# A change to a kernel

A Trainium2 kernel in raw Bass for eight cores. Each change is traced through the code before it is run; then its result is given, and at the end why.

## The inputs

From the reference program:

~~~python
D_MODEL = 1024
BATCH = 1
SEQ = 1024
DEPTH = 1
CHUNK = 64
CONV_DIM = 512
CONV_GROUPS = 8
CONV_WIDTH = 31
N_HEADS = 8
N_KV_HEADS = 2
HEAD_DIM = 64
GQA = N_HEADS // N_KV_HEADS
Q_DIM = N_HEADS * HEAD_DIM
KV_DIM = N_KV_HEADS * HEAD_DIM
MIX_DIM = CONV_DIM + Q_DIM
IN_DIM = 2 * CONV_DIM + Q_DIM + 2 * KV_DIM
WINDOW = 128
WINDOW_CHUNKS = WINDOW // CHUNK
BAND = WINDOW_CHUNKS * CHUNK
D_FF = 2816
N_SUB = 3
RES_WEIGHTS = (0.5, 1.0, 0.5)
EPS = 1e-6
NEG_INF = -1e30
kernel_name = "hymba_conformer_swa_sink_alibi_macaron"
_drawn_inputs = setup_inputs
def setup_inputs(seed: int = 0) -> dict:
    key = jax.random.key(seed)
    ks = jax.random.split(key, 20)
    f32 = jnp.float32
    def nrm(k, shape, fan_in):
        return jax.random.normal(k, shape, f32) * (fan_in ** -0.5)
    return {
        "x": jax.random.normal(ks[0], (BATCH, SEQ, D_MODEL), f32),
        "c": jax.random.normal(ks[1], (BATCH, D_MODEL), f32),
        "ada_w": nrm(ks[2], (DEPTH, D_MODEL, 3 * N_SUB * D_MODEL), D_MODEL),
        "ada_b": 0.01 * jax.random.normal(ks[3], (DEPTH, 3 * N_SUB * D_MODEL), f32),
        "norm_pre": 1.0 + 0.01 * jax.random.normal(ks[4], (DEPTH, N_SUB, D_MODEL), f32),
        "norm_post": 1.0 + 0.01 * jax.random.normal(ks[5], (DEPTH, N_SUB, D_MODEL), f32),
        "ffn1_w_gate": nrm(ks[6], (DEPTH, D_MODEL, D_FF), D_MODEL),
        "ffn1_w_up": nrm(ks[7], (DEPTH, D_MODEL, D_FF), D_MODEL),
        "ffn1_w_down": nrm(ks[8], (DEPTH, D_FF, D_MODEL), D_FF),
        "ffn2_w_gate": nrm(ks[9], (DEPTH, D_MODEL, D_FF), D_MODEL),
        "ffn2_w_up": nrm(ks[10], (DEPTH, D_MODEL, D_FF), D_MODEL),
        "ffn2_w_down": nrm(ks[11], (DEPTH, D_FF, D_MODEL), D_FF),
        "mix_w_in": nrm(ks[12], (DEPTH, D_MODEL, IN_DIM), D_MODEL),
        "conv_w": nrm(ks[13], (DEPTH, CONV_WIDTH, 1, CONV_DIM), CONV_WIDTH),
        "conv_b": 0.01 * jax.random.normal(ks[14], (DEPTH, CONV_DIM), f32),
        "conv_ln_g": 1.0 + 0.01 * jax.random.normal(ks[15], (DEPTH, CONV_DIM), f32),
        "conv_ln_b": 0.01 * jax.random.normal(ks[16], (DEPTH, CONV_DIM), f32),
        "attn_sinks": jax.random.normal(ks[17], (DEPTH, N_HEADS), f32),
        "mix_w_out": nrm(ks[18], (DEPTH, MIX_DIM, D_MODEL), MIX_DIM),
    }
def setup_inputs(seed=0):
    import zlib
    import numpy as np
    out = dict(_drawn_inputs(seed))
    spreads = {}
    factors = {'ada_b': 4.024,
     'norm_pre': 7.872,
     'norm_post': 8.0,
     'conv_b': 64.0,
     'conv_ln_g': 64.0,
     'conv_ln_b': 64.0,
     'attn_sinks': 8.0}
    for name, (base, spread) in spreads.items():
        noise = np.random.default_rng([zlib.crc32(name.encode()), seed]).standard_normal(out[name].shape)
        drawn = base * np.exp(spread * noise) if base else spread * noise
        out[name] = __import__('jax').numpy.asarray(drawn.astype(out[name].dtype))
    for name, factor in factors.items():
        out[name] = (out[name] * factor).astype(out[name].dtype)
    return out
~~~

## The kernel

This version passes the check below. Parts that the changes do not touch are left out, as marked.

~~~python
import numpy as np
import concourse.bass as bass
import concourse.mybir as mybir
from contextlib import ExitStack
from itertools import islice
from concourse.bass_utils import run_bass_kernel_spmd
F32, F32R = mybir.dt.float32, mybir.dt.float32r
ALU, ACT, AX = mybir.AluOpType, mybir.ActivationFunctionType, mybir.AxisListType
N_CORES = 8
P = 128
SEQ, D = 1024, 1024
KT = D // P
OWN = SEQ // N_CORES
CH = 64
HALO = CH
FF = 2816
NF = FF // P
NU = FF // (2 * P)
CONV, TAPS = 512, 31
CT = CONV // P
NH, HD = 8, 64
# ... lines 22 to 25 left out
BLK = 2048
RAW = 8
WS = 5
TOK = (HALO + OWN, HALO + OWN, OWN)
# ... lines 30 to 36 left out
TILES = ([("q", 0), ("q", 1)] + [(t, j) for j in range(CT) for t in "ba"] + [("k", 0), ("v", 0)]
         + [("q", 2), ("q", 3)])
NT = len(TILES)
GLU = 2 + 2 * CT
NEAR = CH // 2
DIAGS = 19
ADA = KT // 2
ROW_MODS = {0: (0, 1, 2, 3), 5: (0, 1, 2, 3), 6: (2, 3), 7: (2, 3), 8: (0, 1, 2, 3)}
PAIR = 2 * P
def ada_blocks(*mods):
    return [("ada", ADA * m + n) for m in mods for n in range(ADA)]
# ... lines 48 to 55 stand in the diff
        return [("g2", f + 1, half) for half in range(2) if f + 1 < NU] + [("dn", 1, f)]
# ... lines 57 to 67 stand in the diff
OUT_ORDER = (2, 3, 0, 1)
# ... lines 69 to 81 stand in the diff
WEIGHTS = [b for b in STREAM if b[0] not in ("ada", "in", "out")]
WN = {b: n for n, b in enumerate(WEIGHTS)}
# ... lines 84 to 86 left out
EARLY = ("g2", 1, 0)
# ... lines 88 to 96 stand in the diff
        if b in IN_PLACE:
# ... lines 98 to 112 left out
def build_program():
# ... lines 114 to 124 left out
    def sb(name, shape, dt=F32):
        return ctx.enter_context(nc.sbuf_tensor(name, shape, dt))
    def sem(name):
        return ctx.enter_context(nc.semaphore(name))
    with ctx:
# ... lines 130 to 136 left out
        x_own, x_halo = sb("x_own_sb", [P, D]), sb("x_halo_sb", [P, D])
# ... lines 138 to 140 left out
        gate_h, yh = ybuf[:, D // 2:D], ybuf[:, 0:D // 2]
# ... lines 142 to 144 left out
        gate_b = sb("gate_b", [P, D])
# ... lines 146 to 154 left out
        hf = hf_buf[:, :].rearrange("p (n t) -> p n t", n=2)
# ... lines 156 to 170 left out
        ident, ones, fold = sb("ident", [P, P]), sb("ones", [P, P]), sb("fold", [P, P])
# ... lines 172 to 174 left out
        amul, gcol = sb("amul", [P, 3, KT]), sb("gcol", [P, 3, KT])
# ... lines 176 to 182 left out
        pgu = ctx.enter_context(nc.psum_tensor("pgu", [P, 4 * 512], F32))
        py = ctx.enter_context(nc.psum_tensor("py", [P, D], F32))
        ph = ctx.enter_context(nc.psum_tensor("ph", [P, D], F32))
        def bank(n):
            return pgu[:, n * 512:(n + 1) * 512]
        def h_view(s):
            return h[:, 0:KT * 2 * TOK[s]].rearrange("p (k c) -> p k c", k=KT)
        T = TOK[0]
# ... lines 191 to 203 left out
        s_view = sbuf_s[:, :].rearrange("p (i k) -> p i k", i=NH)
# ... lines 205 to 215 stand in the diff
        c_in, cols_in, x_in, xh_in = sem("c_in"), sem("cols_in"), sem("x_in"), sem("xh_in")
        y_out = sem("y_out")
        const_r, dist_r, iota_r, lnh_r = sem("const_r"), sem("dist_r"), sem("iota_r"), sem("lnh_r")
        c_mm, thc_r, silu_r = sem("c_mm"), sem("thc_r"), sem("silu_r")
        thcol_r, silucol_r = sem("thcol_r"), sem("silucol_r")
        row_mm, row_r, col_mm, grp_r = sem("row_mm"), sem("row_r"), sem("col_mm"), sem("grp_r")
# ... lines 222 to 228 stand in the diff
        act1_hi_r, act1_lo_r = sem("act1_hi_r"), sem("act1_lo_r")
        half_r, mean0_r = sem("half_r"), sem("mean0_r")
        gB_r, uB_r, th_r = sem("gB_r"), sem("uB_r"), sem("th_r")
        g_sum, sg_r, u_sum, a_r = sem("g_sum"), sem("sg_r"), sem("u_sum"), sem("a_r")
        th2_r, sg2_r, a2_r, a2_mm, act2_hi_r, act2_lo_r = (
            sem("th2_r"), sem("sg2_r"), sem("a2_r"), sem("a2_mm"), sem("act2_hi_r"), sem("act2_lo_r"))
        gdiag_r, gb_mm, gb_r = sem("gdiag_r"), sem("gb_mm"), sem("gb_r")
        hsq_r, hs_mm, gh_r, fold_r = sem("hsq_r"), sem("hs_mm"), sem("gh_r"), sem("fold_r")
        x1_r, x1h_r = sem("x1_r"), sem("x1h_r")
# ... lines 238 to 242 left out
        s_mm, s_r, mx_r, p_r, pn_r = sem("s_mm"), sem("s_r"), sem("mx_r"), sem("p_r"), sem("pn_r")
        pT_mm, pTa_r, pTv_r, o_mm = sem("pT_mm"), sem("pTa_r"), sem("pTv_r"), sem("o_mm")
# ... lines 245 to 248 left out
        act_self, dve_self, pool_self = sem("act_self"), sem("dve_self"), sem("pool_self")
# ... lines 250 to 270 left out
            return raw[:, slot, :], raw_in[slot], 16 * (turn + 1)
# ... lines 272 to 278 stand in the diff
            return py[:, half * 512:half * 512 + 4 * HALO]
# ... lines 280 to 292 left out
        def used(b):
            if b[0] == "gu":
                return up_mm, b[1] + 1
# ... lines 296 to 302 stand in the diff
                n = OUT_ORDER.index(b[1])
                return (py_mm, 4) if 2 * n + 2 == KT else (out_mm, 2 * n + 2)
            return proj_mm, 2 * b[1] + 2
        def split_at(b):
            return WN[b] + 1 + min(WN[b] + 1, len(HALVED))
# ... lines 308 to 314 stand in the diff
        @block.sync
        def _(sp):
            sp.dma_start(c_row[:, :], c_d).then_inc(c_in, 16)
            sp.dma_start(cols[:, :], cols_d).then_inc(cols_in, 16)
# ... lines 319 to 322 left out
            for b in STREAM:
# ... lines 324 to 330 left out
                elif old[0] == "ada":
                    sp.wait_ge(ada_used, 2 * (DVE_ADAS.index(old) + 1))
                elif old[:2] == ("dn", 0) or old[0] in ("in", "out"):
                    sp.wait_ge(*used(old))
                else:
# ... lines 336 to 346 stand in the diff
            pool.memset(ones[:, :], 1.0)
# ... lines 348 to 374 left out
        def _(a):
            one = Chain(a, act_self)
            act_fn = nc.scalar.activation
            def split_hi(b, first=0, end=BLK):
                src, landed, count = raw_at(b)
                a.wait_ge(landed, count)
                if WN[b] >= WS:
                    a.wait_ge(*used(WEIGHTS[WN[b] - WS]))
                act_fn(split_of(b)[0][:, first:end], src[:, first:end], ACT.Copy).then_inc(hi_r, 1)
# ... lines 384 to 389 left out
            def halo_sq(n, src):
                act_fn(act[:, 4 * P:8 * P], src, ACT.Square, accum_out=ssq[:, n, 1:2]).then_inc(hsq_r, 1)
            def halo_root(n):
                a.wait_ge(hs_mm, n + 1)
                act_fn(root[:, n, 1:2], halo_sum(n), ACT.Sqrt, bias=eps_col[:, :], scale=1.0 / D).then_inc(ssqh_r, 1)
            loads = iter(range(8))
            def first_copy(n):
# ... lines 397 to 399 left out
                act_fn(first_row[:, n % 2, :], first_at(n)[0], ACT.Copy).then_inc(row_r, 1)
            def first_group(half):
                a.wait_ge(row_mm, PE_ADAS.index(GROUPS[0][2 * half + 1]) + 1)
                act_fn(mod_rows[0][half], (ph[:, 512:1024], bank(3))[half], ACT.Copy).then_inc(grp_r, 1)
# ... lines 404 to 410 stand in the diff
            def half_root(k, n):
# ... lines 412 to 422 left out
            def pre_norm(s):
                for n in range(2):
# ... lines 425 to 430 stand in the diff
                    return
                n, T = 2 * s + jj, TOK[s]
                a.wait_ge(t_mm, n + 1)
                a.wait_ge(mods_r, mods_at(3 * s + 1, 2 * jj))
                if n >= 2:
                    a.wait_ge(h_lo_r, n - 1)
                for i in range(2):
# ... lines 438 to 443 stand in the diff
            def h2_part(j, at, src):
                return act_fn(h2[:, j, at], src, ACT.Identity, bias=modcol[:, 3, j:j + 1], scale=amul[:, 1, j:j + 1])
            def mixer_own(jj):
                a.wait_ge(mods_r, mods_at(4))
# ... lines 448 to 459 left out
            def ffn1():
                for f in range(NF):
# ... lines 462 to 479 left out
                    act_fn(uB[:, :], up[:, T:2 * T], ACT.Copy).then_inc(uB_r, 1)
                    if f + 3 < NF:
# ... lines 482 to 487 stand in the diff
                    a.wait_ge(down_mm, NF // 2 + f - 2)
                act_fn(act2(f)[:, 0:2 * P], bank(2 + f % 2)[:, 0:2 * P], ACT.Copy).then_inc(act2_hi_r, 1)
# ... lines 490 to 501 stand in the diff
                    act_fn(th[:, :], bank(f % 2)[:, 0:2 * P], ACT.Tanh, scale=0.5).then_inc(th2_r, 1)
                    if f == GATE2:
# ... lines 504 to 506 left out
            def gate(s):
# ... lines 508 to 530 stand in the diff
            act_fn(ybuf[:, :], pgu[:, 0:D], ACT.Tanh, scale=0.5).then_inc(thc_r, 1)
# ... lines 532 to 541 left out
            h_hi(0, 3)
# ... lines 543 to 558 stand in the diff
                    a.wait_ge(u_r, j - 1)
                act_fn(th_of(j)[:, NEAR:T], bank((2 * j + 2) % 4)[:, NEAR:T], ACT.Tanh, scale=0.5).then_inc(pth_r, 1)
            def evict(ti):
# ... lines 562 to 564 left out
                if kind == "q":
                    last = act_fn(q_buf[:, :, j, :], src[:, HALO:T].rearrange("p (c t) -> p c t", c=2), ACT.Copy,
                                  scale=float(HD) ** -0.5)
# ... lines 568 to 584 left out
            def exps(kv):
                heads = slice(4 * kv, 4 * kv + 4)
                a.wait_ge(mx_r, kv + 1)
                for i in range(4 * kv, 4 * kv + 4):
# ... lines 589 to 608 stand in the diff
            for ti in range(GLU + 2, NT):
                evict(ti)
            tap_diags(DIAGS + 6, PE_TAPS)
# ... lines 612 to 628 stand in the diff
            act_fn(mix_a[:, :, :].rearrange("p g (c t) -> p c g t", c=2),
                   ph[:, 0:512].rearrange("p (c g t) -> p c g t", c=2, g=4), ACT.Copy).then_inc(o_hi_r, 1)
# ... lines 631 to 634 left out
            for ct in range(CT):
                last = act_fn(ybuf[:, 512 + P * ct:512 + P * (ct + 1)], cacc[:, ct, :], ACT.Tanh,
# ... lines 637 to 645 stand in the diff
            ffn2()
            post_norm(2)
        @block.vector
        def _(dve):
            one = Chain(dve, dve_self)
            TTo, TS, STT = nc.vector.tensor_tensor, nc.vector.tensor_scalar, nc.vector.scalar_tensor_tensor
            def split_lo(b):
                dve.wait_ge(hi_r, split_at(b))
                hi, lo = split_of(b)
                TTo(lo, raw_at(b)[0], hi.bitcast(F32), ALU.subtract).then_inc(lo_r, 1)
# ... lines 656 to 663 left out
            def ada(b, r):
                src, landed, count = raw_at(b)
# ... lines 666 to 668 left out
                half = src[:, r * D:(r + 1) * D]
# ... lines 670 to 677 left out
            def modulation(m, first, end, group=None):
                s, part, at = m // 3, m % 3, slice(first, end)
                sums = modacc[:, m, at]
                if group is not None:
                    dve.wait_ge(col_mm, ADA + group + 1)
                    c = 2 * GROUPS[group].index(("ada", ADA * m + first // 2))
                    for n in range(0, end - first, CT):
                        one(nc.vector.tensor_reduce(modacc[:, m, first + n:first + n + CT],
                                                    partial_sums(group, c + n, c + n + CT), AX.X, ALU.add))
                elif m == 0:
                    dve.wait_ge(col_mm, end // 2)
                    sums = first_at(first // 2)[1]
                else:
                    dve.wait_ge(ada_used, 2 * (DVE_ADAS.index(("ada", ADA * m + (end - 1) // 2)) + 1))
                def of(n):
                    return cols[:, n + first:n + end]
                ins = STT(modcol[:, m, at], sums, 0.5, of(ADAB + KT * m),
                          ALU.mult, ALU.add)
                if part == 1:
                    one(ins)
                    ins = STT(amul[:, s, at], modcol[:, m, at], 1.0, of(NPRE + KT * s),
                              ALU.add, ALU.mult)
                if part == 2:
                    one(ins)
                    ins = STT(gcol[:, s, at], modcol[:, m, at], RES[s], of(NPOST + KT * s), ALU.mult, ALU.mult)
                ins.then_inc(mods_r, 1)
            def gate_diag(s):
                dve.wait_ge(mods_r, mods_at(3 * s + 2))
                for j in range(KT):
                    last = TS(gate_buf[s][:, j * P:(j + 1) * P], ones[:, :], gcol[:, s, j:j + 1], None, ALU.mult)
                last.then_inc(gdiag_r, 1)
# ... lines 709 to 781 left out
            def ffn1():
                for f in range(NF):
# ... lines 784 to 789 left out
                    TTo(gs[:, :], G[:, 0:T], gB[:, :], ALU.add).then_inc(g_sum, 1)
                    if f:
# ... lines 792 to 799 stand in the diff
                        gate_diag(0)
                    dve.wait_ge(th_r, f + 1)
                    STT(sg[:, 0:T], th[:, 0:T], 1.0, gs[:, :], ALU.add, ALU.mult).then_inc(sg_r, 1)
                    dve.wait_ge(uB_r, f + 1)
                    TTo(us[:, :], up[:, 0:T], uB[:, :], ALU.add).then_inc(u_sum, 1)
                    dve.wait_ge(u_sum, f + 1)
                    dve.wait_ge(sg_r, f + 1)
# ... lines 807 to 812 stand in the diff
                at = act2(f)
                TTo(at[:, 2 * P:4 * P], bank(2 + f % 2)[:, 0:2 * P], at[:, 0:2 * P].bitcast(F32),
                    ALU.subtract).then_inc(act2_lo_r, 1)
# ... lines 816 to 829 stand in the diff
                    dve.wait_ge(sg2_r, f + 1)
# ... lines 831 to 837 left out
            def residual(s):
# ... lines 839 to 845 left out
# ... lines 846 to 856 stand in the diff
# ... lines 857 to 860 left out
            def halo_input():
                dve.wait_ge(ssqh_r, 3)
                InverseNorm(r_x, 2, 1).all()
# ... lines 864 to 869 stand in the diff
# ... lines 870 to 884 left out
            def halo_gate():
                dve.wait_ge(gh_r, 1)
                dve.wait_ge(hsq_r, 2)
                TTo(yh, ph[:, 0:512], gate_h, ALU.mult)
# ... lines 889 to 928 left out
# ... lines 929 to 941 stand in the diff
# ... lines 942 to 964 left out
            def conv_taps(count):
                for ct, tap in islice(taps, count):
                    conv_tap(ct, tap)
# ... lines 968 to 981 left out
            def weights(kv):
                heads = slice(4 * kv, 4 * kv + 4)
                dve.wait_ge(p_r, kv + 1)
                one(TTo(sm[:, DEN, heads], sm[:, SUMS, heads], sm[:, ES, heads], ALU.add))
                one(nc.vector.reciprocal(sm[:, RDEN, heads], sm[:, DEN, heads]))
                for i in range(4 * kv, 4 * kv + 4):
                    last = TS(s_view[:, i, :], s_view[:, i, :], sm[:, RDEN, i:i + 1], None, ALU.mult)
# ... lines 989 to 1013 stand in the diff
            one(TTo(ln_var[:, :], ln_var[:, :], ln_r[:, :], ALU.mult))
# ... lines 1015 to 1023 left out
            last.then_inc(laf_r, 1)
# ... lines 1025 to 1041 stand in the diff
            residual(2)
        @block.tensor
        def _(pe):
# ... lines 1045 to 1048 left out
            def transposes(s):
                T = TOK[s]
# ... lines 1051 to 1056 stand in the diff
                        last.then_inc(t_mm, 1)
# ... lines 1058 to 1063 left out
            def own_transposes():
                pe.wait_ge(gb_r, 1)
                pe.wait_ge(gh_r, 1)
# ... lines 1067 to 1072 stand in the diff
                        last.then_inc(to_mm, 1)
# ... lines 1074 to 1079 left out
            def keep_busy(dst, count):
                for _ in range(count):
                    mm(dst[:, 0:2 * P], ident[:, :], dist[:, :, :].rearrange("p c k -> p (c k)"), start=True, stop=True)
            def halo_total(n):
                pe.wait_ge(fold_r, 2)
                pe.wait_ge(hsq_r, n + 1)
                mm(halo_sum(n), fold[:, :], ssq[:, n, 1:2], start=True, stop=True).then_inc(hs_mm, 1)
            def row_part(m, blocks, tiles=range(KT)):
                for i in blocks:
                    src, landed, count = raw_at(("ada", ADA * m + i))
# ... lines 1090 to 1095 left out
            def group_mm(g, blocks):
                for i in blocks:
                    src, landed, count = raw_at(GROUPS[g][i])
                    pe.wait_ge(landed, count)
                    dst = group_dst(g, i)
                    for k in range(KT):
                        q = slice(32 * (k % 4), 32 * (k % 4) + 32)
                        last = mm(dst[q, :], silu_pad[:, k, :], src[:, k * PAIR:(k + 1) * PAIR], start=k < 4, stop=k >= 4)
                    last.then_inc(row_mm, 1)
            def group_cols(g, cols):
                for j in cols:
                    last = nc.tensor.transpose(turned_rows(g, j), mod_rows[min(g, 1)][j // CT][:, j % CT * P:(j % CT + 1) * P],
                                               ident[:, :])
# ... lines 1109 to 1116 stand in the diff
                pe.wait_ge(landed, count)
                if n >= 2:
                    pe.wait_ge(mods_r, mods_at(1, 2 * (n - 2)))
# ... lines 1120 to 1220 left out
            def own_rows(f):
                b = ("dn", 0, f // 2)
                wait_split(pe, b)
                pe.wait_ge(act1_lo_r, f + 1)
                (hi, lo), (w_h, w_l) = act1_split(f), halves(b)[f % 2]
                for n in range(2):
                    d = slice(n * 512, (n + 1) * 512)
                    mm(py[:, d], hi, w_h[:, d], start=f == 0, stop=False)
                    mm(py[:, d], hi, w_l[:, d], start=False, stop=False)
                    last = mm(py[:, d], lo, w_h[:, d], start=False, stop=f == NF - 1)
                    if f == NF - 1:
                        last.then_inc(py_mm, 1)
                if f % 2 and f < NF - 1:
                    last.then_inc(down_mm, 1)
# ... lines 1235 to 1250 left out
            def gate_part(s, parts):
# ... lines 1252 to 1258 stand in the diff
            def ffn1():
                for f in range(2, NF):
# ... lines 1261 to 1265 left out
                    if f > 2:
                        own_rows(f - 2)
# ... lines 1268 to 1275 stand in the diff
                    pe.wait_ge(act2_lo_r, f - 1)
# ... lines 1277 to 1279 left out
            def ffn2():
                hv = h_view(2)
                for f in range(NU):
                    if f >= 2:
                        pe.wait_ge(a2_r, f - 1)
                    for half in range(2):
# ... lines 1286 to 1288 left out
                        wait_split(pe, b)
# ... lines 1290 to 1298 stand in the diff
                                pe.wait_ge(h_lo_r, 4 + 1)
                            for k, i in tiles:
                                last = mm(bank(f % 2), hv[:, k, OWN:2 * OWN], hi[:, i, :], start=False, stop=k == KT - 1)
# ... lines 1302 to 1310 stand in the diff
                        gate(2)
# ... lines 1312 to 1319 left out
            ffn1()
# ... lines 1321 to 1336 stand in the diff
                pe.wait_ge(landed, count)
                w = src[:, (ti % 2) * D:(ti % 2 + 1) * D]
                at = slice({"q": HALO, "a": NEAR, "b": NEAR}.get(TILES[ti][0], 0), T)
                for k in tiles:
                    last = mm(bank(ti % 4)[:, at], w[:, k * P:(k + 1) * P], h2[:, k, at], start=k == 0, stop=k == KT - 1)
                if k == KT - 1:
                    last.then_inc(proj_mm, 1)
            def tile(ti):
                if ti >= 4:
                    kind, j = TILES[ti - 4]
                    if kind == "b":
                        pe.wait_ge(pth_r, j + 1)
                    elif kind == "a":
                        pe.wait_ge(u_r, j + 1)
                    else:
                        pe.wait_ge(kvq_r, j + 1 if kind == "q" else 3)
                part(ti, range(KT))
# ... lines 1354 to 1360 left out
            def out_rows(*kts):
                src, landed, count = raw_at(("out", kts[0] // 2))
# ... lines 1363 to 1365 left out
                for n in range(2):
# ... lines 1367 to 1370 left out
                    if kt == CT - 1:
                        last.then_inc(py_mm, 1)
                if kt != CT - 1:
                    last.then_inc(out_mm, 2)
# ... lines 1375 to 1385 stand in the diff
                tile(ti)
# ... lines 1387 to 1391 left out
            for kv in range(2):
                rows = slice(kv * HD, (kv + 1) * HD)
                for c in range(2):
                    for g in range(2):
                        i = 2 * c + g
                        last = mm(bank(kv)[:, i * P:(i + 1) * P],
                                  q_buf[rows, c, 2 * g:2 * g + 2, :].rearrange("p g t -> p (g t)"),
# ... lines 1399 to 1418 stand in the diff
                    at = (4 * kv + 2 * c) * P
# ... lines 1420 to 1438 stand in the diff
def kernel(x, c, ada_w, ada_b, norm_pre, norm_post, ffn1_w_gate, ffn1_w_up, ffn1_w_down,
# ... lines 1440 to 1459 left out
    both = np.stack([arr(w)[0].reshape(2, KT // 2, P, NU, 2 * P) for w in (ffn2_w_gate, ffn2_w_up)], axis=4)
# ... lines 1461 to 1468 left out
        at = starts[kind](j)
# ... lines 1470 to 1473 left out
        at = [kt * P] if kt < CT else [CONV + (kt - 4) * HD, CONV + kt * HD]
# ... lines 1475 to 1493 left out
~~~

## The check

Each version is built for the chip and then run in the instruction-level simulator with its race detector on. The run must end, and the outputs must be finite and agree with the reference within bounds. A version can fail by a data race, a semaphore race, a deadlock, NaN or inf, wrong values, a read of memory that it has not written, or a refusal by the build. The simulator fills memory that was never written with NaN and refuses most reads of bytes that still belong to an earlier tile.

## Change 1, to the kernel above

~~~diff
--- before.py
+++ after.py
@@ -48,8 +48,6 @@
 def spread(blocks, steps):
     return [[b for n, b in enumerate(blocks) if n * steps // len(blocks) == i] for i in range(steps)]
 def unit_down(f):
-    if f < 3:
-        return [("dn", 0, 0)] if f == 2 else []
     return [("dn", 0, f // 2)] if f % 2 else []
 def unit_blocks(w, f):
     if w:
@@ -57,11 +55,11 @@
     todo = [("gu", f + 3)] if f + 3 < NF else []
     return todo if f else [("gu", 2)] + todo
 INPUT_BY = ("SSSV", "SVSS")
-GATE2 = 6
+GATE2 = 7
 ADA2 = ada_blocks(6, 7)
 ADA0 = ada_blocks(0, 1)
 LATE = ADA2[4:6]
-ADA1_UNITS = (2, 4, 5, 6, 8, 9, 10, 12, 13, 14, 16, 18, NF - 2, NF - 1)
+ADA1_UNITS = (3, 4, 5, 6, 8, 9, 10, 12, 13, 14, 16, 18, NF - 2, NF - 1)
 ADA1 = [[b for b, u in zip(ada_blocks(2, 3) + ADA2[0:2] + ada_blocks(4), ADA1_UNITS) if u == f] for f in range(NF)]
 GATE1, GATE_2 = ada_blocks(5), ada_blocks(8)
 CONV_DVE, CONV_PE = (0, 1, 2), (3,)
@@ -69,13 +67,13 @@
 PE_TAPS = TAPS * len(CONV_PE)
 POOL_DIAG = [n % 5 in (1, 3) if n < DIAGS else n % 4 == 1 for n in range(PE_TAPS)]
 GROUPS = [GATE1, ADA2[2:4] + ADA2[6:8], GATE_2]
-MIX = [*GROUPS[0], ("in", 0), ("in", 1), ("g2", 0, 0), ("in", 2), ("g2", 0, 1), ("in", 3), ("g2", 1, 0), ("in", 4),
-       ("g2", 1, 1), ("in", 5), ("dn", 1, 0), ("in", 6), ("out", 2), ("out", 3), ("out", 0), ("out", 1), *LATE,
-       *GROUPS[1], *GROUPS[2]]
+MIX = [*GROUPS[0], ("in", 0), ("in", 1), ("g2", 0, 0), ("in", 2), ("g2", 0, 1), ("in", 3), ("g2", 1, 0), ("in", 4), ("in", 5),
+       ("in", 6), ("out", 2), *GROUPS[1][:2], ("out", 3), *GROUPS[1][2:], ("out", 0), LATE[0], ("out", 1), LATE[1],
+       *GROUPS[2][:2], ("g2", 1, 1), *GROUPS[2][2:], ("dn", 1, 0)]
 STREAM = [ADA0[0], ADA0[4], ("gu", 0)] + [ADA0[n] for n in (1, 5, 2, 6)] + [("gu", 1), ADA0[7], ADA0[3]]
-for unit in range(NF):
+for unit in range(NF - 1):
     STREAM += unit_down(unit) + unit_blocks(0, unit) + ADA1[unit]
-STREAM += MIX
+STREAM += ADA1[NF - 1] + unit_down(NF - 1) + MIX
 for unit in range(NU):
     STREAM += [b for b in unit_blocks(1, unit) if b not in MIX]
 AT = {b: n for n, b in enumerate(STREAM)}
@@ -88,9 +86,10 @@
 AHEAD = (EARLY, ("g2", 1, 1), ("dn", 1, 0))
 IN_PLACE = (("g2", 0, 0), ("g2", 0, 1), *AHEAD)
 DN_SLOTS = 2
-FREED = [*[("in", n) for n in range(NT // 2)], GROUPS[1][0], ("out", 2), ("out", 3), LATE[0], ("out", 0), LATE[1], ("out", 1),
-         *GROUPS[1][1:], *GROUPS[2]]
-LATER = [*GROUPS[1][1:], *GROUPS[2], *[("g2", 2, half) for half in range(2)], ("dn", 1, 1)]
+OUT_PARTS = (slice(0, 512), slice(512, 768), slice(768, D))
+FREED = [*[("in", n) for n in range(NT // 2)], *GROUPS[1], ("out", 2), ("out", 3), LATE[0], ("out", 0), LATE[1], ("out", 1),
+         *GROUPS[2]]
+LATER = [("out", 1), LATE[1], *GROUPS[2], *[("g2", 2, half) for half in range(2)], ("dn", 1, 1)]
 def raw_homes():
     home, held, oldest = {}, [[] for _ in range(RAW)], list(range(RAW))
     for b in STREAM:
@@ -205,11 +204,11 @@
         gate_buf = (ybuf, gate_b, x_halo)
         first_row = xn[:, 0:2 * PAIR].rearrange("p (i n) -> p i n", i=2)
         def turned_rows(g, j):
-            dst = (ph, py, ph)[g]
+            dst = (ph, pgu[:, D:2 * D], ph)[g]
             return dst[:, (j * P + (0, 512)[g == 0]) % D:][:, 0:P]
         def partial_sums(g, first, end):
             at = (first * P + (0, 512)[g == 0]) % D
-            parts = (ph, py, ph)[g][:, at:at + (end - first) * P].rearrange("p (j q r) -> p j q r", q=4, r=32)
+            parts = (ph, pgu[:, D:2 * D], ph)[g][:, at:at + (end - first) * P].rearrange("p (j q r) -> p j q r", q=4, r=32)
             return parts[:, :, :, 0]
         raw_in = [sem(f"raw_in{i}") for i in range(RAW)]
         early_in = [sem(f"early_in{i}") for i in range(WS)]
@@ -222,7 +221,7 @@
         ada_used, mods_r = sem("ada_used"), sem("mods_r")
         hi_r, lo_r = sem("hi_r"), sem("lo_r")
         ssq_r, ssqh_r, xhat_r, xhath_r = sem("ssq_r"), sem("ssqh_r"), sem("xhat_r"), sem("xhath_r")
-        t_mm, h_hi_r, h_lo_r = sem("t_mm"), sem("h_hi_r"), sem("h_lo_r")
+        t_mm, h_hi_r, h_lo_r, hi0_r = sem("t_mm"), sem("h_hi_r"), sem("h_lo_r"), sem("hi0_r")
         to_mm, th_mm, h2a_r, h2v_r = sem("to_mm"), sem("th_mm"), sem("h2a_r"), sem("h2v_r")
         gate_mm, up_mm, g2_mm, down_mm = sem("gate_mm"), sem("up_mm"), sem("g2_mm"), sem("down_mm")
         halo_mm, py_mm = sem("halo_mm"), sem("py_mm")
@@ -272,7 +271,7 @@
         def group_dst(g, i):
             if g == 0:
                 return (ph[:, 512:1024] if i < 2 else bank(3))[:, i % 2 * PAIR:(i % 2 + 1) * PAIR]
-            return (None, pgu, ph)[g][:, i * PAIR:(i + 1) * PAIR]
+            return (None, pgu[:, D:2 * D], ph)[g][:, i * PAIR:(i + 1) * PAIR]
         def own_bank(jj):
             return bank(jj)[:, 0:2 * OWN]
         def halo_bank(half):
@@ -296,7 +295,7 @@
             if b[0] == "g2":
                 return g2_mm, 2 * b[1] + b[2] + 1
             if b[0] == "dn" and b[1] == 0:
-                return (py_mm, 2) if 2 * b[2] + 2 == NF else (down_mm, b[2] + 1)
+                return (halo_mm, 1) if 2 * b[2] + 2 == NF else (down_mm, b[2] + 1)
             if b[0] == "dn":
                 return down_mm, NF // 2 + b[2]
             if b[0] == "out":
@@ -308,7 +307,7 @@
         def split_of(b):
             return w_hi[:, WN[b] % WS, :], w_lo[:, WN[b] % WS, :]
         def mods_at(m, j=KT - 1):
-            return {1: 2 * (j // 2) + 2, 2: 9, 3: 10, 4: 12, 5: 13, 6: 15, 7: 14 if j < CT else 16, 8: 17}[m]
+            return {1: 2 * (j // 2) + 2, 2: 9, 3: 10, 4: 12, 5: 13, 6: 15, 7: 14 if j < CT else 16, 8: 18}[m]
         def wait_split(eng, b):
             eng.wait_ge(lo_r, split_at(b))
         block = ctx.enter_context(nc.Block())
@@ -336,11 +335,10 @@
                     wait_split(sp, old)
                 dst, landed, _ = raw_at(b)
                 sp.dma_start(dst, sources[b[0]](b)).then_inc(landed, 16)
-            for n in range(2):
-                d = slice(n * D // 2, (n + 1) * D // 2)
+            for n, d in enumerate(OUT_PARTS):
                 sp.wait_ge(x1_r, 5 + n)
                 sp.dma_start(y_d[:, d], x_own[:, d]).then_inc(y_out, 16)
-            sp.wait_ge(y_out, 32)
+            sp.wait_ge(y_out, 16 * len(OUT_PARTS))
         @block.gpsimd
         def _(pool):
             one = Chain(pool, pool_self)
@@ -404,7 +402,7 @@
             def group_rows(g):
                 a.wait_ge(row_mm, PE_ADAS.index(GROUPS[g][-1]) + 1)
                 a.wait_ge(col_mm, ADA + g)
-                act_fn(x_halo[:, :], (None, pgu, ph)[g][:, 0:PAIR * len(GROUPS[g])], ACT.Copy).then_inc(grp_r, 1)
+                act_fn(x_halo[:, :], (None, pgu[:, D:2 * D], ph)[g][:, 0:PAIR * len(GROUPS[g])], ACT.Copy).then_inc(grp_r, 1)
             def load_table(fn):
                 n = next(loads)
                 act_fn(loaded[:, n:n + 1], eps_col[:, :], fn)
@@ -425,6 +423,8 @@
                     d = slice(n * 512, (n + 1) * 512)
                     a.wait_ge(x1_r, 2 * s - 1 + n)
                     act_fn(sbuf_s[:, d], x_own[:, d], ACT.Square, accum_out=half_ssq[:, 2 * s - 1, n:n + 1]).then_inc(half_r, 1)
+                    if s == 1 and n == 0:
+                        halo_root(1)
                 half_root(2 * s - 1, 2 * s)
             def h_hi(s, jj):
                 if INPUT_BY[s // 2][jj] == "V":
@@ -438,6 +438,11 @@
                     j = 2 * jj + i
                     last = act_fn(hf[:, n % 2, i * T:(i + 1) * T], t_bank(s, jj)[:, i * T:(i + 1) * T], ACT.Identity,
                                   bias=modcol[:, 3 * s, j:j + 1], scale=amul[:, s, j:j + 1])
+                    if s == 2 and jj == 0:
+                        one(last)
+                        act_fn(h_view(s)[:, j, 0:T], hf[:, n % 2, i * T:(i + 1) * T], ACT.Copy).then_inc((hi0_r, h_hi_r)[i], 1)
+                if s == 2 and jj == 0:
+                    return
                 one(last)
                 act_fn(h_view(s)[:, 2 * jj:2 * jj + 2, 0:T],
                        hf[:, n % 2, 0:2 * T].rearrange("p (i t) -> p i t", i=2), ACT.Copy).then_inc(h_hi_r, 1)
@@ -482,6 +487,12 @@
                         split_hi(("gu", f + 3))
                 act1_hi(NF - 1)
                 load_table(ACT.Sqrt)
+            def last_gate_diag(half):
+                a.wait_ge(mods_r, mods_at(8))
+                for j in range(half * CT, (half + 1) * CT):
+                    last = act_fn(gate_buf[2][:, j * P:(j + 1) * P], ones[:, :], ACT.Copy, scale=gcol[:, 2, j:j + 1])
+                if half:
+                    last.then_inc(gdiag_r, 1)
             def act2_hi(f):
                 a.wait_ge(a2_mm, f + 1)
                 if f >= 2:
@@ -490,12 +501,14 @@
             def ffn2():
                 for f in range(NU):
                     for n, b in enumerate(unit_blocks(1, f)):
-                        if b not in AHEAD:
+                        if b != EARLY:
                             split_hi(b)
                         if f and n == 0:
                             act2_hi(f - 1)
                     if f == 1:
                         group_rows(2)
+                    if f in (GATE2 - 2, GATE2 - 1):
+                        last_gate_diag(f - GATE2 + 2)
                     a.wait_ge(g2_mm, 2 * f + 2)
                     if f:
                         a.wait_ge(sg2_r, f)
@@ -508,23 +521,20 @@
                 a.wait_ge(gb_mm, s + 1)
                 if s:
                     a.wait_ge(x1_r, 2 * s)
-                act_fn(gate_b[:, :], (pgu[:, 0:2 * 512], None, ph[:, :])[s], ACT.Copy).then_inc(gb_r, 1)
+                act_fn(gate_b[:, :], (pgu[:, 0:2 * 512], py[:, :], ph[:, :])[s], ACT.Copy).then_inc(gb_r, 1)
             def post_norm(s):
-                if s == 0:
-                    for n in range(2):
-                        at = slice(n * HALO, (n + 1) * HALO)
-                        last = act_fn(gate_h[at, :], pgu[at, n * 512:(n + 1) * 512], ACT.Copy)
-                    last.then_inc(gh_r, 1)
-                    a.wait_ge(halo_mm, 1)
-                    halo_sq(1, ph[:, 0:512])
                 for n in range(2):
                     d = slice(n * 512, (n + 1) * 512)
                     a.wait_ge(py_mm, 2 * s + n + 1)
                     act_fn(sbuf_s[:, d], py[:, d], ACT.Square, accum_out=half_ssq[:, 2 * s, n:n + 1]).then_inc(half_r, 1)
                 half_root(2 * s, 2 * s + 1)
-                if s == 0:
-                    halo_root(1)
-                    first_group(0)
+            def halo_post_norm():
+                for n in range(2):
+                    at = slice(n * HALO, (n + 1) * HALO)
+                    last = act_fn(gate_h[at, :], pgu[at, n * 512:(n + 1) * 512], ACT.Copy)
+                last.then_inc(gh_r, 1)
+                a.wait_ge(halo_mm, 1)
+                halo_sq(1, ph[:, 0:512])
             a.wait_ge(cols_in, 16)
             act_fn(tanh_col[:, :], cols[:, CCOL:CCOL + KT], ACT.Tanh, scale=0.5).then_inc(thcol_r, 1)
             a.wait_ge(c_mm, 1)
@@ -543,16 +553,19 @@
             ffn1()
             gate(0)
             post_norm(0)
+            halo_post_norm()
             pre_norm(1)
+            first_group(0)
             first_group(1)
             mixer_own(0)
             a.wait_ge(x1h_r, 1)
             halo_sq(2, xh)
             mixer_own(2)
             halo_root(2)
+            split_hi(("g2", 0, 0))
             mixer_halo()
             load_table(ACT.Tanh)
-            split_hi(("g2", 0, 0))
+            split_hi(("g2", 0, 1))
             def gated(j):
                 a.wait_ge(proj_mm, 2 * j + 3)
                 if j >= 2:
@@ -589,20 +602,19 @@
                     act_fn(s_view[:, i, :], s_view[:, i, :], ACT.Exp, bias=sm[:, NEGM, i:i + 1],
                            accum_out=sm[:, SUMS, i:i + 1])
                 act_fn(sm[:, ES, heads], sm[:, DIFF, heads], ACT.Exp).then_inc(p_r, 1)
+            a.wait_ge(col_mm, ADA + 1)
             evict(0)
             evict(1)
             gated(0)
-            split_hi(("g2", 0, 1))
             tap_diags(0, 6)
-            split_hi(EARLY)
             gated(1)
             mixer_gate_diag()
+            split_hi(EARLY)
             gated(2)
             tap_diags(6, 12)
             gated(3)
-            split_hi(("g2", 1, 1))
             tap_diags(12, DIAGS)
-            split_hi(("dn", 1, 0))
+            gate(1)
             for ti in range(GLU, GLU + 2):
                 evict(ti)
             tap_diags(DIAGS, DIAGS + 6)
@@ -612,17 +624,17 @@
             a.wait_ge(vt_mm, 1)
             act_fn(v_tok[:, :, :], bank(2)[:, 0:256].rearrange("p (c d) -> p c d", c=2), ACT.Copy).then_inc(vt_r, 1)
             exps(0)
+            exps(1)
             a.wait_ge(tap_mm, PE_TAPS)
             for n, ct in enumerate(CONV_PE):
                 last = act_fn(cacc[:, ct, :], ph[:, P * n:P * (n + 1)], ACT.Identity, bias=convb_col[:, ct:ct + 1])
             last.then_inc(conv_a, 1)
-            exps(1)
-            load_table(ACT.Sqrt)
             def turned(kv):
                 a.wait_ge(pT_mm, kv + 1)
                 act_fn(pT[:, kv * 512:(kv + 1) * 512], bank(kv), ACT.Copy).then_inc(pTa_r, 1)
             turned(0)
             turned(1)
+            load_table(ACT.Sqrt)
             a.wait_ge(cen_r, 1)
             act_fn(ybuf[:, 0:512], cacc[:, :, :].rearrange("p c t -> p (c t)"), ACT.Square).then_inc(sq_r, 1)
             a.wait_ge(o_mm, 1)
@@ -637,9 +649,9 @@
                               bias=lnb_col[:, ct:ct + 1], scale=lng_col[:, ct:ct + 1])
             last.then_inc(lth_r, 1)
             load_table(ACT.Sqrt)
+            group_rows(1)
             post_norm(1)
             pre_norm(2)
-            group_rows(1)
             for jj in range(4):
                 h_hi(2, jj)
             load_table(ACT.Tanh)
@@ -792,8 +804,9 @@
                         act1_lo(f - 1)
                     else:
                         split_lo_half(HALVED[2], 1)
-                    for b in unit_down(f):
-                        split_lo(b)
+                    if f > 1:
+                        for b in unit_down(f):
+                            split_lo(b)
                     if f < NF - 1:
                         adas(ADA1[f])
                     if f == NF - 2:
@@ -807,6 +820,8 @@
                     if f >= 4:
                         dve.wait_ge(down_mm, f // 2 - 1)
                     STT(act1(f), us[:, :], 0.5, sg[:, 0:T], ALU.mult, ALU.mult).then_inc(a_r, 1)
+                    if f == 1:
+                        split_lo(("dn", 0, 0))
                 act1_lo(NF - 1)
             def act2_lo(f):
                 dve.wait_ge(act2_hi_r, f + 1)
@@ -816,14 +831,12 @@
             def ffn2():
                 for f in range(NU):
                     for n, b in enumerate(unit_blocks(1, f)):
-                        if b not in AHEAD:
+                        if b != EARLY:
                             split_lo(b)
                         if f and n == 0:
                             act2_lo(f - 1)
-                    if f == 2:
-                        modulation(8, 0, KT, 2)
-                    if f == GATE2 - 1:
-                        gate_diag(2)
+                    if f in (GATE2 - 4, GATE2 - 3):
+                        modulation(8, (f - GATE2 + 4) * CT, (f - GATE2 + 5) * CT, 2)
                     gate_up = bank(f % 2)
                     dve.wait_ge(th2_r, f + 1)
                     STT(sg[:, :], th[:, :], 1.0, gate_up[:, 0:2 * P], ALU.add, ALU.mult).then_inc(sg2_r, 1)
@@ -846,11 +859,11 @@
                 dve.wait_ge(ssq_r, 2 * s + 2)
                 InverseNorm(r_y, 2 * s + 1, 0, halves=2 * s).all()
                 dve.wait_ge(dve_self, at)
-                for n in range(2):
-                    d = slice(n * 512, (n + 1) * 512)
+                for d in OUT_PARTS if s == 2 else (slice(0, 512), slice(512, D)):
                     STT(x_own[:, d], xn[:, d], r_y[:, 0:1], x_own[:, d], ALU.mult, ALU.add).then_inc(x1_r, 1)
             def second_input():
                 first_half(1)
+                halo_gate()
                 dve.wait_ge(ssqh_r, 2)
                 InverseNorm(r_y, 1, 1).all()
                 dve.wait_ge(mean0_r, 2)
@@ -864,6 +877,8 @@
                 halo_hat(1)
             def third_input():
                 first_half(3)
+                modulation(6, KT // 2, KT, 1)
+                modulation(7, KT // 2, KT, 1)
                 dve.wait_ge(mean0_r, 4)
                 dve.wait_ge(ssq_r, 5)
                 InverseNorm(r_x, 4, 0, halves=3).all()
@@ -929,13 +944,13 @@
             h_lo(0, 3)
             ffn1()
             adas(ADA1[NF - 1])
-            halo_gate()
             residual(0)
             second_input()
             mixer_own()
             halo_input()
             mixer_halo()
             split_lo(("g2", 0, 0))
+            split_lo(("g2", 0, 1))
             dve.wait_ge(lnh_r, 1)
             dve.wait_ge(dist_r, 1)
             chain = [0, 0]
@@ -989,25 +1004,24 @@
                 last.then_inc(pn_r, 1)
             glu(0)
             modulation(5, 0, KT, 0)
-            conv_taps(6)
-            split_lo(("g2", 0, 1))
+            conv_taps(8)
             glu(1)
-            conv_taps(10)
-            split_lo(EARLY)
+            conv_taps(15)
             glu(2)
-            conv_taps(10)
+            conv_taps(15)
             glu(3)
-            conv_taps(50)
+            conv_taps(48)
             alibi(0)
             alibi(1)
+            weights(0)
+            conv_taps(4)
+            weights(1)
             conv_taps(TAPS * CT)
-            weights(0)
-            weights(1)
             dve.wait_ge(mean_mm, 1)
             for ct in range(CT):
                 last = STT(cacc[:, ct, :], ph[:, 512:640], -1.0 / CONV, cacc[:, ct, :], ALU.mult, ALU.add)
             last.then_inc(cen_r, 1)
-            split_lo(("g2", 1, 1))
+            split_lo(EARLY)
             dve.wait_ge(lroot_r, 1)
             TS(ln_var[:, :], ph[:, 640:768], 1.0 / CONV, EPS, ALU.mult, ALU.add)
             one(nc.vector.reciprocal(ln_r[:, :], ln_root[:, :]))
@@ -1025,17 +1039,12 @@
             dve.wait_ge(laf_r, 1)
             dve.wait_ge(lth_r, 1)
             STT(ybuf[:, 512:1024], ybuf[:, 512:1024], 1.0, ybuf[:, 0:512], ALU.add, ALU.mult).then_inc(lf_r, 1)
-            dve.wait_ge(gb_mm, 2)
-            nc.vector.tensor_copy(gate_b[:, :], pgu[:, 1024:2048]).then_inc(gb_r, 1)
-            split_lo(("dn", 1, 0))
             adas(LATE)
             residual(1)
             third_input()
             h_full(2, 1)
             h_lo(2, 0)
             h_lo(2, 1)
-            modulation(6, KT // 2, KT, 1)
-            modulation(7, KT // 2, KT, 1)
             h_lo(2, 2)
             h_lo(2, 3)
             ffn2()
@@ -1051,6 +1060,8 @@
                 for j in range(KT):
                     if j % CT == 0:
                         pe.wait_ge(xhat_r, 4 + j // CT if s else 1)
+                    if s and j == CT:
+                        pe.wait_ge(mods_r, mods_at(7))
                     at = (j % 2 + 1) * T
                     last = nc.tensor.transpose(t_bank(s, j // 2)[:, at - OWN:at], hat_own[s][:, j * P:(j + 1) * P], ident[:, :])
                     if s == 2 and j % 2:
@@ -1067,6 +1078,8 @@
                 for j in range(KT):
                     if j % CT == 0:
                         pe.wait_ge(xhat_r, 2 + j // CT)
+                    if j == 6:
+                        pe.wait_ge(grp_r, 2)
                     last = nc.tensor.transpose(own_bank(j // 2)[:, j % 2 * OWN:(j % 2 + 1) * OWN],
                                                hat_own[1][:, j * P:(j + 1) * P], ident[:, :])
                     if j % 2:
@@ -1109,8 +1122,6 @@
                 return last
             def group_down(g):
                 pe.wait_ge(grp_r, g + 2)
-                if g == 1:
-                    pe.wait_ge(x1_r, 3)
                 group_cols(g, range(2 * len(GROUPS[g]))).then_inc(col_mm, 1)
             def first_rows(n):
                 src, landed, count = raw_at(ADA0[n])
@@ -1252,7 +1263,7 @@
                 pe.wait_ge(gdiag_r, s + 1)
                 for n in range(2 * parts[0], 2 * parts[-1] + 2):
                     d = slice(n * P, (n + 1) * P)
-                    last = nc.tensor.transpose((pgu, pgu[:, 1024:2048], ph)[s][:, d], gate_buf[s][:, d], ident[:, :])
+                    last = nc.tensor.transpose((pgu, py, ph)[s][:, d], gate_buf[s][:, d], ident[:, :])
                 return last
             def gate(s):
                 gate_part(s, range(4)).then_inc(gb_mm, 1)
@@ -1268,8 +1279,8 @@
                 own_rows(NF - 2)
                 pe.wait_ge(u_sum, NF - 1)
                 gate(0)
+                own_rows(NF - 1)
                 halo_rows(NF - 2)
-                own_rows(NF - 1)
             def act_rows(f):
                 pe.wait_ge(a2_r, f + 1)
                 if f >= 2:
@@ -1290,9 +1301,11 @@
                         hi, lo = (x.rearrange("p (k n) -> p k n", k=KT // 2) for x in split_of(b))
                         for jj in range(2 * half, 2 * half + 2):
                             tiles = [(k, k - half * KT // 2) for k in (2 * jj, 2 * jj + 1)]
-                            if f == 0:
-                                pe.wait_ge(*((h_lo_r, 4 + jj + 1) if jj else (h_hi_r, "".join(INPUT_BY)[:5].count("S"))))
+                            if f == 0 and jj:
+                                pe.wait_ge(h_lo_r, 4 + jj + 1)
                             for k, i in tiles:
+                                if f == 0 and jj == 0:
+                                    pe.wait_ge(*((h_hi_r, "".join(INPUT_BY)[:5].count("S")) if k else (hi0_r, 1)))
                                 mm(bank(f % 2), hv[:, k, 0:OWN], hi[:, i, :], start=k == 0, stop=False)
                                 mm(bank(f % 2), hv[:, k, 0:OWN], lo[:, i, :], start=False, stop=False)
                             if f == 0 and jj == 0:
@@ -1302,9 +1315,6 @@
                         last.then_inc(g2_mm, 1)
                     if f:
                         down2(f - 1)
-                    else:
-                        pe.wait_ge(mods_r, mods_at(7))
-                        group_mm(2, range(2, 4))
                     if f == 1:
                         group_down(2)
                     if f == GATE2:
@@ -1321,16 +1331,7 @@
             group_mm(0, range(0, 1))
             halo_total(1)
             group_mm(0, range(1, 4))
-            pe.wait_ge(grp_r, 1)
-            group_cols(0, range(0, 4))
-            pe.wait_ge(gb_r, 1)
-            pe.wait_ge(gh_r, 1)
-            keep_busy(bank(0), 1)
-            pe.wait_ge(grp_r, 2)
-            pe.wait_ge(x1_r, 1)
-            group_cols(0, range(4, 8)).then_inc(col_mm, 1)
             own_transposes()
-            halo_total(2)
             def part(ti, tiles):
                 b = ("in", ti // 2)
                 src, landed, count = raw_at(b)
@@ -1375,11 +1376,18 @@
             for jj in range(KT // 2):
                 pe.wait_ge((h2a_r, h2v_r)[jj % 2], jj // 2 + 1)
                 part(0, range(2 * jj, 2 * jj + 2))
+                if jj == 0:
+                    halo_total(2)
+            part(1, range(0, 2))
             halo_transposes()
-            tile(1)
+            part(1, range(2, KT))
+            group_cols(0, range(KT)).then_inc(col_mm, 1)
             pe.wait_ge(h2a_r, 3)
             pe.wait_ge(h2v_r, 3)
-            for ti in range(2, GLU + 2):
+            for ti in range(2, GLU):
+                tile(ti)
+            gate_part(1, range(0, 4)).then_inc(gb_mm, 1)
+            for ti in range(GLU, GLU + 2):
                 tile(ti)
             conv(0, 12)
             for ti in range(GLU + 2, NT):
@@ -1399,20 +1407,21 @@
                                   k_buf[rows, c * CH:c * CH + P], start=True, stop=True)
                 last.then_inc(s_mm, 1)
             conv(12, TAPS)
+            def turn_weights(kv):
+                pe.wait_ge(pn_r, kv + 1)
+                for i in range(4):
+                    last = nc.tensor.transpose(bank(kv)[:, i * P:(i + 1) * P], s_view[:, 4 * kv + i, :], ident[:, :])
+                last.then_inc(pT_mm, 1)
             pe.wait_ge(vt_r, 1)
-            gate_part(1, range(0, 4)).then_inc(gb_mm, 1)
+            group_mm(1, range(0, 2))
+            turn_weights(0)
+            group_mm(1, range(2, 3))
+            turn_weights(1)
             pe.wait_ge(conv_a, 1)
             pe.wait_ge(conv_v, len(CONV_DVE))
             for ct in range(CT):
                 last = mm(ph[:, 512:640], ones[:, :], cacc[:, ct, :], start=ct == 0, stop=ct == CT - 1)
             last.then_inc(mean_mm, 1)
-            def turn_weights(kv):
-                pe.wait_ge(pn_r, kv + 1)
-                for i in range(4):
-                    last = nc.tensor.transpose(bank(kv)[:, i * P:(i + 1) * P], s_view[:, 4 * kv + i, :], ident[:, :])
-                last.then_inc(pT_mm, 1)
-            turn_weights(0)
-            turn_weights(1)
             for kv in range(2):
                 pe.wait_ge(pTa_r, kv + 1)
                 for c in range(2):
@@ -1420,19 +1429,17 @@
                     last = mm(ph[kv * HD:(kv + 1) * HD, 256 * c:256 * (c + 1)],
                               v_tok[:, c, kv * HD:(kv + 1) * HD], pT[:, at:at + 2 * P], start=True, stop=True)
             last.then_inc(o_mm, 1)
+            group_mm(1, range(3, 4))
             pe.wait_ge(sq_r, 1)
             for ct in range(CT):
                 last = mm(ph[:, 640:768], ones[:, :], ybuf[:, P * ct:P * (ct + 1)], start=ct == 0, stop=ct == CT - 1)
             last.then_inc(var_mm, 1)
-            group_mm(1, range(0, 1))
+            pe.wait_ge(gb_r, 2)
             for kt in (*range(CT, KT, 2), *range(0, CT, 2)):
                 out_rows(kt, kt + 1)
-            group_mm(1, range(1, 4))
-            group_mm(2, range(0, 2))
-            pe.wait_ge(gb_r, 2)
-            pe.wait_ge(grp_r, 3)
+            group_down(1)
+            group_mm(2, range(0, 4))
             transposes(2)
-            group_down(1)
             ffn2()
     return nc
 _PROGRAM = {}
~~~

### Trace

1. Hunks in order.
- `unit_down`, `ADA1_UNITS`, `GATE2` 6→7, `MIX`, `STREAM`, `FREED`, `LATER`: order of weight loads and splits, raw slots.
- `OUT_PARTS`: output stored in three pieces, `x1_r` 5..7, `y_out` 48.
- `turned_rows`, `partial_sums`, `group_dst`, `group_rows`: group 1 moves to `pgu[:, D:2*D]` (banks 2 and 3).
- `hi0_r` is new; `used(("dn",0,10))` becomes `halo_mm`; `mods_at(8)` becomes 18.
- ACT: `halo_root(1)` in `pre_norm(1)`; `h_hi(2,0)` split per column; `last_gate_diag`; gate 1 evicted from `py`; `halo_post_norm`; moved splits, table loads and `group_rows(1)`.
- DVE: `dn 0` split at f=1, modulation 8 in two halves, `halo_gate` moved, modulations 6 and 7 moved into `third_input`.
- PE: waits in `transposes` and `own_transposes`; order of halo/own rows; `ffn2` wait on `hi0_r`; group and gate matmuls moved.

2. Weight order. Units now give gu2, gu3, dn0, gu4, gu5, dn1, gu6. The DVE splits dn0 at the end of f=1 and later downs at the top of f=3, 5 and so on. The lines that split the `gu` blocks and `raw_homes` are left out, so the whole slot map cannot be run. At the tail, dn(1,0) stands five after dn(0,10) in `WEIGHTS`, so they share a split slot. With `halo_rows` last, `(halo_mm, 1)` is the later use. No contradiction is visible.

3. Output. `residual(2)` makes three `x1_r` increments after 4, giving 5, 6, 7. SP waits for `5 + n` with n=0,1,2, then 16*3=48. The slices 0:512, 512:768 and 768:1024 cover D.

4. Modulation counts. 5 gives 13, the first half of 7 gives 14, the second halves of 6 and 7 give 15 and 16, and 8 gives 17 and 18. For 8 at first=4, `GROUPS[2].index` is 2 and c=4, matching turned columns 4..7. `col_mm` is ADA+3=7. ACT at f=5 waits for 18, produced by the DVE at f=3 and f=4, and PE's `group_down(2)` at f=1 feeds that. No cycle. `last_gate_diag` overwrites `x_halo` only after 18, so the transposes that read it have finished.

5. Does gate 1 in `py` meet the halo transposes? `halo_bank` is in `py`. PE waits for `h2a_r` 3 and `h2v_r` 3 before tile 2, hence before `gate_part(1)`. ACT copies `py` to `gate_b` after `gb_mm` 2, and `pe.wait_ge(gb_r, 2)` precedes `out_rows`. That use is ordered.

6. Group 0. `group_cols(0, range(KT))` lost its own `grp_r` and `x1_r` waits. `own_transposes` now has `grp_r` 2 at j==6, earlier on PE. The `ph[:, 0:512]` half is read by `halo_gate`, whose `yh` feeds the halo input that `halo_transposes` uses; PE issues those first. The address of `halo_sum` is left out, so the placement of `halo_total(2)` among `part(0)` calls cannot be closed fully; its wait on `hsq_r` 3 is met by ACT after `mixer_own(0)`, which needs only earlier PE work.

7. Group 1 in banks 2 and 3. `vt_r` precedes the first `group_mm(1, ...)` write to bank 2, and v has left bank 3 by then. PE `group_down(1)` waits for `grp_r` 3, so ACT has read the rows. The DVE reads the turned columns in `third_input` up to `mods_r` 16, and PE waits for 16 at j==CT in `transposes(2)`. This shows that tiles jj=2,3 of `t_bank(2, .)` lie on banks 2 and 3.

8. Group 2 in `ph`: all four blocks are written after `out_rows`, which depend on the LayerNorm and attention results taken from `ph`. `group_rows(2)` reads them at f=1, so `ph` cannot also hold `t_bank(2, .)`.

9. Now `h_hi(2, 0)` with T=128. ACT runs, for i=0: Identity from `t_bank(2,0)[:, 0:128]` to `hf`, `one(last)`, Copy to `h_view(2)[:, 0]`, with `.then_inc((hi0_r, h_hi_r)[i], 1)` raising `hi0_r` to 1. For i=1 it runs a further Identity that reads `t_bank(2,0)[:, 128:256]`, and only then raises `h_hi_r` to 4.

PE at f=0, half 0, jj=0, k=0 waits only for `(hi0_r, 1)` and then issues `mm(bank(f % 2), hv[:, k, 0:OWN], hi[:, i, :], start=k == 0, ...)`. That is `bank(0)[:, 0:256]`: `hi` has 256 columns. The wait for `h_hi_r` 4 stands before k=1, too late for this write.

10. Is `t_bank(2,0)` bank 0? Its definition is left out. The earlier version waited for `grp_r` 3 (group rows then in `pgu` banks 0 and 1) and `gb_r` 2 (banks 2 and 3) directly before `transposes(2)`, so the four tiles lie in `pgu`. Step 7 puts jj=2,3 on banks 2 and 3. `py` is excluded, since the earlier `group_down(1)` wrote all of it straight after those transposes; `ph` by step 8. Tiles 0 and 1 therefore have banks 0 and 1. Before the change, PE wrote bank 0 after waiting only for `h_hi_r` 4, the end of tile 0. Tile 1 is read by the DVE in `h_full(2, 1)`, which that count does not cover. Only tile 0 on bank 0 fits the version that passes.

11. Does anything else order ACT's second Identity before the PE write? `wait_split` concerns g2(0,0), split long before. `mods_at(7)` at j==CT comes from the DVE. `h_lo_r` 5 is waited for after the hi-part products. `one(last)` for i=0 guards `hf` within ACT only. None covers the i=1 read.

So PE may overwrite columns 128:256 of bank 0, holding transposed column j=1, while or before ACT reads them. Even without shared bytes, the Trainium skill's PSUM page says that a TensorE write and a ScalarE read on one bank and quadrant at once raise a collision.

12. Remaining places. `last_gate_diag` uses Copy from SBUF `ones` with a per-partition SBUF `scale`, which the activation page allows. `group_rows(1)` before `post_norm(1)` waits on row products that PE issues before `out_rows`; no cycle. `transposes(2)` waits for 16, reached by DVE after `group_down(1)`, which precedes it on PE.

13. Weighing: the orderings that can be traced elsewhere hold, with hidden slot lines as the remainder. The early release through `hi0_r` frees bank 0 for PE one activation too soon, and no other semaphore covers it. The forecast is a data race on PSUM bank 0 at the start of `ffn2`; wrong values would only follow from it.

Verdict before the run: it fails with a data race (chance of passing: 13 in 100).

### Result

The version failed with a data race.

~~~text
PsumBankConflict: PSUM bank conflict (core 0): PE WRITE(pgu) and the earlier Activation READ(pgu) both use PSUM bank 0, partitions 0-31, and nothing orders them: the earlier instruction is Activation instruction #245 and engine PE is only synchronized with Activation instructions through #244.
Prior Instruction I-884 : ACT Activation out=[dt.float32@hf_buf_set+128:[[768, 128], [1, 128]]] in=[dt.float32@pgu_set+128:[[2048, 128], [1, 128]], dt.float32@modcol_set+49:[[72, 128], [1, 1]], dt.float32@amul_set+17:[[24, 128], [1, 1]], 0] func=ActivationFunctionType.Identity  update:S[act_self]++1
Current Instruction I-3772 :  PE Matmult out=[dt.float32@pgu_set:[[2048, 128], [1, 512]]] in=[dt.float32r@w_hi_set+6144:[[10240, 128], [1, 512]], dt.float32r@h_set:[[3072, 128], [1, 128]]] start_tensor_calc=True stop_tensor_calc=False tile_size=(128, 128) tile_position=(0, 0) 
~~~

## Trying a fix

Steps 9 to 11 found it. I-884, Activation #245, is the i=1 Identity reading `pgu`+128. I-3772 is the k=0 matmul writing bank 0, released by `hi0_r` from the preceding Copy, #244. Both reads must precede the release; the Copies can stay separate.

~~~diff
--- before.py
+++ after.py
@@ -439,10 +439,9 @@
                     last = act_fn(hf[:, n % 2, i * T:(i + 1) * T], t_bank(s, jj)[:, i * T:(i + 1) * T], ACT.Identity,
                                   bias=modcol[:, 3 * s, j:j + 1], scale=amul[:, s, j:j + 1])
-                    if s == 2 and jj == 0:
-                        one(last)
-                        act_fn(h_view(s)[:, j, 0:T], hf[:, n % 2, i * T:(i + 1) * T], ACT.Copy).then_inc((hi0_r, h_hi_r)[i], 1)
+                one(last)
                 if s == 2 and jj == 0:
+                    for i in range(2):
+                        act_fn(h_view(s)[:, i, 0:T], hf[:, n % 2, i * T:(i + 1) * T], ACT.Copy).then_inc((hi0_r, h_hi_r)[i], 1)
                     return
-                one(last)
                 act_fn(h_view(s)[:, 2 * jj:2 * jj + 2, 0:T],
                        hf[:, n % 2, 0:2 * T].rearrange("p (i t) -> p i t", i=2), ACT.Copy).then_inc(h_hi_r, 1)
~~~

Both Identities now finish before the first Copy raises `hi0_r`, so the k=0 matmul meets no pending ACT read of bank 0. The second Copy reads only `hf` and still raises `h_hi_r` to 4 before k=1. The counts of `hi0_r` and `h_hi_r` and the space stay the same. The remaining risk is a second fault later in `ffn2`, among the moved splits, `last_gate_diag` and the raw slots, which the first report may have hidden. The printed orderings there hold, so passing is likelier than not. Chance of passing: 80 in 100.

The patched version passed the check.

The run confirms that the order closes the reported conflict and that no second fault stops this check; the patched version was not run on a chip. The patch cures the fault: both Identities now precede `hi0_r`. It keeps the separate release of the first column and gives up that release before the second Identity. The hunk was tested alone. The printed code shows no other place with this split.

## Why change 1 failed

A TensorE write that overwrites a PSUM bank must be ordered after every other engine's earlier access to the same bank and quadrant, by the signal that releases it or by another wait. Here only `hi0_r` could do that for ACT's reads, and it came before the second one. Before the change, one Copy after both Identities raised the count that PE awaited, which protected both reads.

On the chip, the PSUM page says that a TensorE write and a ScalarE read on one bank and quadrant at the same time raise an error, and the read mostly gets wrong data; here the matmul also overwrites the bytes that are read (not run).

The trace in hindsight. The forecast was right, and steps 9 to 11 decided it. The message's 512-column output shows one number false. Step 9: "`bank(0)[:, 0:256]`: `hi` has 256 columns"; BLK=2048 over KT // 2 = 4 tiles gives 512 columns, the whole bank.

Step 10 inferred bank 0 because `t_bank` is left out; the result settles it. Steps 2 and 6 rested on left-out slot maps and the address of `halo_sum`. The pass of the patched version, which keeps those lines, shows that neither fails this check.

To carry over. When a signal is split so that a consumer may start earlier, check that every other engine's earlier access to the memory the consumer overwrites (for PSUM, to the same bank and quadrant) is ordered before that write, by the first signal or by another wait, as well as that the operand it announces is ready.
